# A change to a kernel

A Trainium2 kernel in raw Bass. Each change is traced through the code before it is run; then its result is given, and at the end why.

## The inputs

From the reference program:

~~~python
D_MODEL = 1024
BATCH = 1
SEQ = 512
DEPTH = 2
HEAD_DIM = 64
N_HEADS = 16
DIL_WINDOWS = (128, 512, 2048)
DIL_RATES = (1, 4, 16)
N_DIL = 3
N_KV_HEADS = 2
CMP_STRIDE = 16
CMP_LEN = 32
CMP_HIDDEN = 128
SEL_BLOCK = 64
N_SELECT = 16
SLIDE_WINDOW = 512
D_FF = 2816
Q_BLOCK = 128
ROPE_THETA = 10000.0
EPS = 1e-6
DEPTH_2 = 1
D_MIX = D_MODEL
D_LRU = D_MIX // 2
D_CONV = D_MIX - D_LRU
LRU_HEADS = 8
LRU_HEAD_DIM = D_LRU // LRU_HEADS
LRU_CONV_WIDTH = 4
LRU_C = 8.0
LRU_A_MIN = 0.9
LRU_A_MAX = 0.999
CONV_GROUPS = 8
CONV_GROUP_DIM = D_CONV // CONV_GROUPS
CONF_KERNEL = 31
PEER_HEADS = 8
PEER_N_KEYS = 128
PEER_N_EXPERTS = PEER_N_KEYS ** 2
PEER_D_QUERY = 256
PEER_HALF = PEER_D_QUERY // 2
PEER_TOPK = 16
PEER_BLOCK = 128
_drawn_inputs = setup_inputs
def setup_inputs(seed=0):
    out = dict(first_inputs(seed))
    for name, value in second_inputs(seed + 1).items():
        if name != "x":
            out[name + "_2"] = value
    return out
def setup_inputs(seed=0):
    import zlib
    import numpy as np
    out = dict(_drawn_inputs(seed))
    spreads = {}
    factors = {'a_q_gain': 6.881,
     'a_k_gain': 7.149,
     'kv_norm_g': 4.644,
     'kv_k_gain': 8.0,
     'b_q_gain': 8.0,
     'lru_b_rg_2': 36.591,
     'lru_b_ig_2': 7.661,
     'conf_norm_g_2': 13.964,
     'conf_norm_b_2': 15.289,
     'beta_lru_2': 17.473,
     'beta_conv_2': 18.682,
     'ffn_norm_g_2': 15.642,
     'final_norm_g_2': 8.694,
     'mix_norm_g_2': 2.744}
    for name, (base, spread) in spreads.items():
        noise = np.random.default_rng([zlib.crc32(name.encode()), seed]).standard_normal(out[name].shape)
        drawn = base * np.exp(spread * noise) if base else spread * noise
        out[name] = __import__('jax').numpy.asarray(drawn.astype(out[name].dtype))
    for name, factor in factors.items():
        out[name] = (out[name] * factor).astype(out[name].dtype)
    return out
~~~

## The kernel

This version passes the check below. Parts that the changes do not touch are left out, as marked.

~~~python
import concourse.bass as bass
import numpy as np
from concourse import mybir
from contextlib import ExitStack
F32 = mybir.dt.float32
F32R = mybir.dt.float32r
BF16 = mybir.dt.bfloat16
U32 = mybir.dt.uint32
ALU = mybir.AluOpType
ACT = mybir.ActivationFunctionType
AX = mybir.AxisListType
P = 128
T = 512
D = 1024
KT = D // P
# ... lines 16 to 22 left out
NB = T // P
# ... lines 24 to 39 left out
def scratch(k, ctx, name, shape, dt=F32):
    k.made += 1
    return ctx.enter_context(k.nc.sbuf_tensor(f"{name}_{k.made}", shape, dt))
def signals(k, ctx, prefix, names):
    made = {n: ctx.enter_context(k.nc.semaphore(prefix + n)) for n in names}
    ctx.callback(lambda: [k.nc.gpsimd.sem_clear(sem) for sem in made.values()])
    return made
# ... lines 47 to 63 left out
def split_hi(k, i, c):
    if isinstance(i, int) and i * 2 + c >= N_SLABS:
        return
    k.nc.scalar.wait_ge(k.raw_in[c % 2], 16 * (i + c // 2 + 1))
    k.nc.scalar.wait_ge(k.slab_used, 2 * i + c + 1)
    k.nc.scalar.activation(k.whi[:, c % 2, :], k.raw[:, c % 2, :], ACT.Copy).then_inc(k.hi_in, 1)
def split_lo(k, i, c):
# ... lines 71 to 74 left out
    nc.vector.tensor_tensor(k.wlo[:, c % 2, :], k.raw[:, c % 2, :], k.whi[:, c % 2, :].bitcast(F32),
                            ALU.subtract).then_inc(k.raw_free, 1)
def slab_ready(k, i, c):
    k.nc.tensor.wait_ge(k.raw_free, 2 * i + c + 3)
def mm3(k, out, slot, col, rhs_hi, rhs_lo, start, stop, m=P):
    mm = k.nc.tensor.matmul
    hi, lo = k.whi[:, slot, col:col + m], k.wlo[:, slot, col:col + m]
    mm(out, hi, rhs_hi, start=start, stop=False)
    mm(out, hi, rhs_lo, start=False, stop=False)
    return mm(out, lo, rhs_hi, start=False, stop=stop)
def mm3_moving(k, out, x_hi, x_lo, slot, col, n, start, stop):
    mm = k.nc.tensor.matmul
    hi, lo = k.whi[:, slot, col:col + n], k.wlo[:, slot, col:col + n]
    mm(out, x_hi, hi, start=start, stop=False)
    mm(out, x_hi, lo, start=False, stop=False)
    return mm(out, x_lo, hi, start=False, stop=stop)
def col(k, name, j=0, n=1):
    return k.cols[:, COL[name] + j:COL[name] + j + n]
ADA_RING = 4
class Ada:
    def __init__(self, k, ctx, base, ring=ADA_RING):
        self.ring, self.k, self.base = ring, k, base
        made = scratch(k, ctx, "ada_ring", [P, ring, D])
        self.slots = [made[:, j, :] for j in range(ring)]
        self.c = bank(k, 5, D)
        self.s = signals(k, ctx, "ada_", ("c", "used", "read", "cols"))
        self.slot_in = k.mini_in if base else k.init_in
        self.loaded = max(0, base - 2) * 2
# ... lines 103 to 107 left out
    def load(self, eng, d, i, m):
        eng.wait_ge(self.s["used"], 16 * i + m + 1)
# ... lines 110 to 113 left out
    def credit(self, ve):
        ve.sem_inc(self.s["used"], self.ring)
    def add(self, i, m):
        k, ve = self.k, self.k.nc.vector
        ve.wait_ge(self.slot_in[m % self.ring], 16 * (4 * i + self.loaded + m // self.ring + 1))
        slot = self.slots[m % self.ring]
        ve.scalar_tensor_tensor(slot, slot, 1.0, self.c, ALU.mult, ALU.mult,
                                accum_out=k.mod[:, bass.ds(16 * i + m + 8 * self.base, 1)]).then_inc(self.s["used"], 1)
    def columns(self, i, half):
        k, ve = self.k, self.k.nc.vector
        ve.wait_ge(self.s["used"], 16 * i + 8 * half + 8 + self.ring)
        at = bass.ds(16 * i + 8 * (half + self.base), KT)
        ve.tensor_tensor(k.mod[:, at], k.mod[:, at],
                         k.cols[:, bass.ds(16 * i + 8 * (half + self.base) + COL["b_ada"], KT)], ALU.add)\
            .then_inc(self.s["read"], 1)
    def gains(self, groups):
        k, ve = self.k, self.k.nc.vector
        ve.wait_ge(self.s["read"], groups)
        for g in range(self.base, self.base + groups):
            m = k.mod[:, 8 * g:8 * g + 8]
            if g in (9, 10):
                if g == 10:
                    ins = ve.scalar_tensor_tensor(k.gain[:, 48:56], m, 1.0, col(k, "kv_g", 0, 8), ALU.add, ALU.mult)
# ... lines 137 to 140 left out
            if kind == 1:
                ins = ve.scalar_tensor_tensor(k.gain[:, at:at + 8], m, 1.0, col(k, "norm_g", at, 8), ALU.add, ALU.mult)
# ... lines 143 to 145 left out
def stage_init(k, d):
    nc = k.nc
    with ExitStack() as ctx:
        par_in, const, ones = signals(k, ctx, "init_", ("par_in", "const", "ones")).values()
# ... lines 150 to 153 left out
        def _(sp):
# ... lines 155 to 158 left out
            sp.sem_inc(k.n["h"], KT)
# ... lines 160 to 176 left out
        def _(pe):
            pe.sem_inc(k.slab_used, 2)
            pe.wait_ge(ones, 1)
# ... lines 180 to 182 left out
        def _(ve):
            ve.sem_inc(k.raw_free, 2)
            ada.credit(ve)
            nc.vector.memset(k.eps[:], EPS)
            nc.vector.memset(k.ones[:], 1.0).then_inc(ones, 1)
# ... lines 188 to 201 left out
SUM_BANK = 7
def norm_square(k, act, n, t, ring, total=None):
    act.wait_ge(k.n["h"], KT * k.norms + n + 1)
    if total is None:
        if n > 1:
            act.wait_ge(k.n["summed"], KT * k.norms + n - 1)
    elif n > 2:
        act.wait_ge(k.n["summed"], KT * k.norms + n - 2)
    k.nc.scalar.activation(total if total is not None and n == 0 else ring[:, n % 2, :], k.h[:, t, :], ACT.Square)\
        .then_inc(k.n["sq"], 1)
def norm_add(k, ve, n, ring, total):
    ve.wait_ge(k.n["sq"], KT * k.norms + n + 1)
    if n > 1:
        ve.wait_ge(k.n["summed"], KT * k.norms + n - 1)
    k.nc.vector.tensor_tensor(total, total, ring[:, n % 2, :], ALU.add).then_inc(k.n["summed"], 1)
def unread_products(k, b, x, w, count):
    for _ in range(count):
        k.nc.tensor.matmul(bank(k, b), x, w, start=True, stop=True)
def norm_total(k, pe, total, rb=SUM_BANK):
    x, w = k.xh[:, 0, 0:P], k.xl[:, 0, :]
    pe.wait_ge(k.n["h"], KT * k.norms + 2)
    unread_products(k, 0, x, w, 7)
    pe.wait_ge(k.n["summed"], KT * k.norms + KT - 1)
    for b in range(NB):
        last = k.nc.tensor.matmul(bank(k, SUM_BANK, 1, b), total[:, b * P:(b + 1) * P], k.ones[:, 0:1],
                                  start=b == 0, stop=b == NB - 1)
    last.then_inc(k.n["summed"], 1)
    unread_products(k, 0, x, w, 3)
    norm_spread(k, pe, rb, k.norms + 1)
def norm_sum(k, pe, n, ring):
    pe.wait_ge(k.n["sq"], KT * k.norms + n + 1)
    for b in range(NB):
        last = k.nc.tensor.matmul(bank(k, SUM_BANK, 1, b), ring[:, n % 2, b * P:(b + 1) * P], k.ones[:, 0:1],
                                  start=n == 0 and b == 0, stop=n == KT - 1 and b == NB - 1)
    last.then_inc(k.n["summed"], 1)
def norm_warm(k, act):
    k.nc.scalar.activation(k.r4[:, 2, 0:1], k.ident[:, 0:1], ACT.Sqrt)
def norm_std(k, act):
    act.wait_ge(k.n["summed"], KT * k.norms + KT)
    k.nc.scalar.activation(k.r4[:, 0, :], bank(k, SUM_BANK, NB), ACT.Sqrt, scale=1.0 / D, bias=k.eps[:, 0:1])\
        .then_inc(k.n["std"], 1)
def norm_start(k, pe, f):
    pe.wait_ge(k.hi_in, f + 1)
    unread_products(k, 4, k.whi[:, f % 2, 0:P], k.whi[:, f % 2, 0:T], 5)
def norm_rinv(k, ve):
    V = k.nc.vector
    ve.wait_ge(k.n["std"], k.norms + 1)
    V.reciprocal(k.r4[:, 1, :], k.r4[:, 0, :]).then_inc(k.n["r4"], 1)
def norm_spread(k, pe, rb, norms):
    pe.wait_ge(k.n["r4"], norms)
    for b in range(NB):
# ... lines 253 to 266 stand in the diff
        if t > 1:
            ve.wait_ge(k.n["lo"], KT * k.heads + t - 1)
        src, r, dst = k.h[:, t, :], bank(k, rb), stage[:, t % 2, :]
        if permuted:
            src = src.rearrange("p (m r) -> p r m", r=4)
# ... lines 272 to 286 stand in the diff
    mm = k.nc.tensor.matmul
    pe.wait_ge(k.n["hi"], KT * k.heads + t + 1)
    for out, c in zip(outs, cols):
        mm(out, k.whi[:, slot, c:c + P], k.xh[:, t, :], start=t == 0, stop=False)
        mm(out, k.wlo[:, slot, c:c + P], k.xh[:, t, :], start=False, stop=False)
    norm_tile(k, pe, t)
    for out, c in zip(outs, cols):
        last = mm(out, k.whi[:, slot, c:c + P], k.xl[:, t, :], start=False, stop=t == KT - 1)
    return last
def mm3_tile_moving(k, pe, t, outs, slot, c, n):
    mm = k.nc.tensor.matmul
    pe.wait_ge(k.n["hi"], KT * k.heads + t + 1)
    for r, out in enumerate(outs):
        x = k.xh[:, t, r * P:(r + 1) * P]
        mm(out, x, k.whi[:, slot, c:c + n], start=t == 0, stop=False)
        mm(out, x, k.wlo[:, slot, c:c + n], start=False, stop=False)
    norm_tile(k, pe, t)
# ... lines 304 to 310 stand in the diff
    MINIS = ((0, 1, 2), (3, 4, 5), (6, 7))
    LAST = (7, 0, 1, 2, 3, 4, 5, 6)
    with ExitStack() as ctx:
        hh = scratch(k, ctx, "hid_hi", [P, FT, T], F32R)
        hl = scratch(k, ctx, "hid_lo", [P, FT, T], F32R)
        sil = scratch(k, ctx, "silu", [P, 2, T], F32)
        ada = None
# ... lines 318 to 323 stand in the diff
        def up_steps(eng, body):
            with eng.Fori(0, 3) as i:
                for c in range(6):
                    body(3 * i, c, i)
            for c in range(18, n_in):
                body(0, c, None)
        @blk.sync
        def _(sp):
            two_step(sp, n_in + n_out, lambda i, c: load_slab(k, sp, i, c), f + 2)
# ... lines 333 to 340 left out
        def _(act):
            def up(i, c, it):
                act.wait_ge(k.slab_used, 2 * i + f + c + 3)
                act.wait_ge(hid_lo, 2 * i + c + 1)
                nc.scalar.activation(sil[:, c % 2, :], bank(k, c % 2), ACT.Silu).then_inc(silu_ready, 1)
                act.wait_ge(prod_ready, 2 * i + c + 3)
                nc.scalar.activation(hh[:, bass.ds(2 * i + c, 1), :], sil[:, c % 2:c % 2 + 1, :],
                                     ACT.Copy).then_inc(hid_hi, 1)
                split_hi(k, i, f + c + 2)
            norm_high(k, act, sil, norm[1], None if f > 0 else lambda: split_hi(k, 0, f + 1))
            if ada:
                ada.silu_c(act)
            up_steps(act, up)
            two_step(act, n_out - 1, lambda i, c: split_hi(k, i, c), f + n_in + 2)
# ... lines 355 to 363 stand in the diff
            ve.sem_inc(hid_lo, 2)
            if ada:
                ada.credit(ve)
            def up(i, c, it):
                making = ada is not None and it is not None
                if making:
                    for m in MINIS[c % 3]:
                        ada.add(it, KT * (c // 3) + m)
                ve.wait_ge(silu_ready, 2 * i + c + 1)
                nc.vector.tensor_tensor(sil[:, c % 2, :], sil[:, c % 2, :], bank(k, 2 + c % 2),
                                        ALU.mult).then_inc(prod_ready, 1)
                ve.wait_ge(hid_hi, 2 * i + c + 1)
                nc.vector.tensor_tensor(hl[:, bass.ds(2 * i + c, 1), :], sil[:, c % 2:c % 2 + 1, :],
                                        hh[:, bass.ds(2 * i + c, 1), :].bitcast(F32), ALU.subtract).then_inc(hid_lo, 1)
# ... lines 378 to 380 left out
            norm_low(k, ve, sil, norm[0], norm[1], SUM_BANK, between=None if f > 0 else lambda: split_lo(k, 0, f + 1))
# ... lines 382 to 386 left out
            two_step(ve, n_out - 1, lambda i, c: split_lo(k, i, c), f + n_in + 2)
            if ada:
                ve.wait_ge(ada.s["cols"], 1)
            for n, m in enumerate(LAST):
                if n < KT - 1:
                    ve.wait_ge(y_ready, n + 1)
                else:
                    ve.wait_ge(k.slab_used, f + n_in + n_out + 2)
                nc.vector.scalar_tensor_tensor(k.h[:, m, :], bank(k, m), gate[:, m:m + 1], k.h[:, m, :],
# ... lines 396 to 405 stand in the diff
                slab_ready(k, i, f + c)
                pe.wait_ge(prod_ready, 2 * i + c + 1)
                for kt in range(KT if first else 0):
                    last = mm3_tile(k, pe, kt, [bank(k, c % 2), bank(k, 2 + c % 2)], (f + c) % 2,
                                    [kt * 256, kt * 256 + P])
                for half in range(0 if first else 2):
                    for kt in range(KT):
                        last = mm3(k, bank(k, 2 * half + c % 2), (f + c) % 2, kt * 256 + half * P, k.xh[:, kt, :],
                                   k.xl[:, kt, :], kt == 0, kt == KT - 1)
                last.then_inc(k.slab_used, 1)
            if f == 0 or name == "ffn10":
                norm_spread(k, pe, SUM_BANK, k.norms)
            else:
                norm_start(k, pe, f)
# ... lines 420 to 424 left out
            for c in range(18, n_in):
                up(0, c, None)
            def down(i, c, first=False, last_one=False):
                slab_ready(k, i, f + n_in + c)
                for n, m in enumerate((4, 5, 6, 7, 0, 1, 2, 3) if first else LAST if last_one else range(KT)):
                    if first and m == 4:
                        pe.wait_ge(hid_lo, 4)
                    if first and m == 5 and ada:
                        pe.wait_ge(ada.s["read"], 6)
                    if first and m == 0:
                        pe.wait_ge(hid_lo, FT + 2)
                    for r in range(2):
                        t = bass.ds(4 * i + 2 * c + r, 1)
                        last = mm3(k, bank(k, m), (f + n_in + c) % 2, r * D + m * P,
                                   hh[:, t, :].rearrange("p a t -> p (a t)"), hl[:, t, :].rearrange("p a t -> p (a t)"),
# ... lines 440 to 446 stand in the diff
            down(0, 0, first=True)
            two_step(pe, n_out - 2, down, 1)
            down(0, n_out - 1, last_one=True)
    k.heads += 1
    k.norms += 1
def bank(k, b, n=T, at=0):
    return k.ps[:, b * T + at:b * T + at + n]
def heads(ap, n=8):
    return ap.rearrange("p (h d) -> p h d", h=n)
def over_heads(ap, n=8):
    return ap.unsqueeze(1).to_broadcast([P, n, ap.shape[1]])
# ... lines 458 to 461 left out
def stage_project_dilated(k, d, hf, norm, qkT, vt, vw, mask):
    nc = k.nc
    f = FIRST["qkv"] + 18 * hf
    with ExitStack() as ctx:
# ... lines 466 to 476 left out
        def wait_proj(eng, g, c, r):
            if r < NB - 1:
                eng.wait_ge(s["proj"], 9 * g + 3 * c + r + 1)
            else:
                eng.wait_ge(k.slab_used, 6 * g + f + 2 * c + 1 + 3)
# ... lines 482 to 501 left out
        def _(pe):
            pe.sem_inc(s["tr"], 4)
            def group(g, first=False):
                for c in range(3):
                    for part in range(2):
                        slab_ready(k, 3 * g, f + 2 * c + part)
                        early = first and c == 0 and part == 0
# ... lines 509 to 524 left out
                        last.then_inc(k.slab_used, 1)
# ... lines 526 to 543 left out
        def _(act):
            act.sem_inc(s["trc"], 4)
            def group(g, first=False):
                for c in range(3):
                    if not (first and c == 0):
                        split_hi(k, 3 * g, f + 2 * c + 1)
                    if c > 0:
                        for r in range(NB):
                            act.wait_ge(s["tr"], 8 * g + 4 * (c - 1) + r + 5)
                            dst = qkT[:, c - 1, bass.ds(g, 1), :, r * P:(r + 1) * P].rearrange("p a h m -> p (a h) m")
                            nc.scalar.activation(dst, heads(bank(k, 4 + r), 4), ACT.Copy).then_inc(s["trc"], 1)
# ... lines 555 to 570 left out
        def _(ve):
            V = nc.vector
            ve.sem_inc(s["freed"], 4)
            def group(g, first=False):
                for c in range(3):
# ... lines 576 to 584 left out
                    gain = gains[:, bass.ds(g + 3 * c, 1), :]
# ... lines 586 to 588 left out
                    V.tensor_tensor(tab[:, :, 1, 32:64], rope[:, :, 1, 32:64],
                                    gain[:, :, 0:32].to_broadcast([P, NB, 32]), ALU.mult).then_inc(s["tab"], 1)
                    split_lo(k, 3 * g, f + 2 * c + 2)
                    ve.wait_ge(s["tab"], 2 * g + c + 1)
                    for r in range(NB + 1):
                        n = 8 * g + 4 * c + r
                        if r < NB:
                            ve.wait_ge(s["sq"], n + 1)
                            V.tensor_reduce(ss[:], heads(sq[:]), AX.X, ALU.add).then_inc(s["chain"], 1)
# ... lines 598 to 629 left out
def stage_attend_dilated(k, d, hf, qkT, vt, vw, mask):
    nc = k.nc
    U = 4 * NB
    with ExitStack() as ctx:
# ... lines 634 to 658 left out
        def _(pe):
# ... lines 660 to 676 left out
            def turn(u, h2):
                v = 2 * u + h2
                pe.wait_ge(s["scaled"], v + 1)
# ... lines 680 to 723 left out
        def _(act):
# ... lines 725 to 739 left out
            def high(p):
                act.wait_ge(s["pv0"], 2 * p + 2)
                A(out_hi(p), bank(k, 6 + p % 2), ACT.Copy).then_inc(s["high"], 1)
# ... lines 743 to 753 left out
        def _(ve):
# ... lines 755 to 765 left out
            def scaled(u, h2):
                v = 2 * u + h2
                ve.wait_ge(s["exp"], v + 1)
                V.reciprocal(w[:, u % 3, h2:h2 + 1], den[:, u % 3, h2:h2 + 1]).then_inc(s["w"], 1)
                ve.wait_ge(s["w"], v + 1)
                V.tensor_scalar(sm[:, u % 3, h2, :], sm[:, u % 3, h2, :], w[:, u % 3, h2:h2 + 1], None, ALU.mult)\
                    .then_inc(s["scaled"], 1)
            def low(p):
                ve.wait_ge(s["high"], p + 1)
                V.tensor_tensor(out_lo(p), bank(k, 6 + p % 2), out_hi(p).bitcast(F32), ALU.subtract).then_inc(s["o"], 1)
# ... lines 776 to 790 left out
def stage_out_projection(k, name, gate, permuted=False, attention=True, saved=False, lru=None, rb=SUM_BANK):
    nc = k.nc
    f = FIRST[name]
    with ExitStack() as ctx:
        ring = scratch(k, ctx, "norm_ring", [P, 3, T])
        total = ring[:, 2, :]
# ... lines 797 to 809 left out
        def _(pe):
# ... lines 811 to 814 left out
            if lru is not None:
                slab_ready(k, 0, f)
                for kt in (4, 5, 6, 7, 0, 1, 2, 3):
                    if kt < 4:
                        pe.wait_ge(s["lo"], kt + 1)
                    for half in range(2):
                        last = mm3(k, out(half), f % 2, kt * 256 + half * P, k.xh[:, kt, :], k.xl[:, kt, :],
                                   kt == 4, kt == 3)
                        if kt == 3:
                            last.then_inc(k.slab_used if half else s["y"], 1)
            for c in range(0 if lru is None else 1, 4):
                slab_ready(k, 0, f + c)
                for half in range(2):
                    m = 2 * c + half
                    if attention and m == 0:
                        pe.wait_ge(s["lo"], KT)
# ... lines 831 to 833 left out
                    last.then_inc(k.slab_used if half else s["y"], 1)
# ... lines 835 to 853 left out
        def _(ve):
# ... lines 855 to 858 left out
            def low(kt):
                ve.wait_ge(s["hi"], kt + 1)
                nc.vector.tensor_tensor(k.xl[:, kt, :], lru[:, kt, :], k.xh[:, kt, :].bitcast(F32), ALU.subtract)\
                    .then_inc(s["lo"], 1)
# ... lines 863 to 906 left out
def stage_shared_kv(k, d, mod):
# ... lines 908 to 910 left out
    with ExitStack() as ctx:
# ... lines 912 to 1023 left out
        def _(ve):
# ... lines 1025 to 1040 left out
            def norm(c, rows, squares, source, dest, stat, gain):
# ... lines 1042 to 1080 left out
def stage_project_nsa(k, d, norm, qT, gates, rs, kk, kc, vz, vcb, qs, causal, mcmp):
    nc = k.nc
    f = FIRST["wq"]
    with ExitStack() as ctx:
# ... lines 1085 to 1125 left out
        def _(gp):
# ... lines 1127 to 1131 left out
            for h in range(1, 4):
                own, _ = own_rows(h)
# ... lines 1134 to 1136 left out
        def _(pe):
# ... lines 1138 to 1151 left out
            for c in range(2):
                for part in range(2):
                    slab_ready(k, 0, f + 2 * c + part)
                    early = c == 0 and part == 0
# ... lines 1156 to 1188 left out
        def _(act):
# ... lines 1190 to 1198 left out
            for c in range(2):
                if c == 1:
# ... lines 1201 to 1208 left out
                    own, _ = own_rows(0)
# ... lines 1210 to 1233 left out
        def _(ve):
# ... lines 1235 to 1242 left out
            for c in range(2):
# ... lines 1244 to 1246 left out
                if c == 0:
                    ve.wait_ge(s["keys_hi"], 1)
                    V.tensor_tensor(kc[0:HD, 1, :], kcp[:].rearrange("p v n -> p (v n)"), kc[0:HD, 0, :].bitcast(F32), ALU.subtract)
                    V.tensor_tensor(kk[0:HD, 1, :], kT.rearrange("p b v t -> p (b v t)"), kk[0:HD, 0, :].bitcast(F32),
                                    ALU.subtract).then_inc(s["keys_lo"], 1)
                    ve.wait_ge(s["tab"], 1)
                for r in range(NB):
# ... lines 1254 to 1256 left out
                    V.tensor_reduce(ss[:, r, 8 * c:8 * c + 8], heads(sq[:]), AX.X, ALU.add).then_inc(s["red"], 1)
# ... lines 1258 to 1261 left out
                    rope_mul(V, raw, heads(a[:]), heads(b[:]), tab[:, r, 0, :], tab[:, r, 1, :]).then_inc(s["mul"], 1)
                    ve.wait_ge(s["mul"], n + 1)
                    ve.sem_inc(s["freed"], 1)
# ... lines 1265 to 1271 left out
            own, other = own_rows(0)
# ... lines 1273 to 1275 left out
def stage_attend_nsa(k, d, qT, gates, rs, kk, kc, vz, vcb, qs, causal, mcmp):
    nc = k.nc
    NC, G, PAIRS = 32, 2 * NH, NH // 2
    with ExitStack() as ctx:
# ... lines 1280 to 1309 left out
        def queries(h):
            own, other = own_rows(h)
            return own, other, qT[own, :, h // 2, :]
        @blk.gpsimd
        def _(gp):
            for h in range(4, NH):
                own, _, src = queries(h)
                gp.wait_ge(s["s"], item(4 * ((h - 4) // 2) + 2 + h % 2, 3) + 1)
                gp.wait_ge(s["s"], item_c((h - 4) // 2) + 1)
                nc.gpsimd.tensor_copy(qs[own, h % 4, :, :], src).then_inc(s["qhi"], 1)
        @blk.tensor
        def _(pe):
# ... lines 1322 to 1349 left out
            def turn(g, c):
                if c == 0:
                    pe.wait_ge(s["scaled"], g + 1)
# ... lines 1353 to 1384 left out
            for g in range(-4, G + 1):
                ahead, now, turned = g + 4 < G, 0 <= g < G, 0 <= g + 1 < G
# ... lines 1387 to 1414 left out
        def _(act):
# ... lines 1416 to 1426 left out
            def scale_last(g):
                at, n = span(3)
                act.wait_ge(s["w"], g + 1)
                A(sm[:, g % 4, at:at + n], sm[:, g % 4, at:at + n], ACT.Copy, scale=w[:, g % 2, 3:4]).then_inc(s["scaled3"], 1)
            def copy(g, c):
# ... lines 1432 to 1435 left out
                A(pt_at(g, c, 0, WIDTH[c]), bank(k, 2 + n % 4, WIDTH[c]), ACT.Copy).then_inc(s["copied"], 1)
            def copy_c(p):
# ... lines 1438 to 1441 left out
                A(ptc[:, p % 2, :], k.ps[0:2 * NC, (2 + n % 4) * T:(3 + n % 4) * T], ACT.Copy).then_inc(s["copied"], 1)
            def out_high(p):
                act.wait_ge(s["pvc"], p + 1)
                act.wait_ge(s["pv2"], 2 * p + 2)
                A(k.xh[:, p, :], bank(k, 6 + p % 2), ACT.Copy).then_inc(s["xh"], 1)
# ... lines 1447 to 1465 left out
        def _(ve):
# ... lines 1467 to 1488 left out
            def scale(g, b):
# ... lines 1490 to 1493 left out
                if b == 2:
                    last.then_inc(s["scaled"], 1)
            def staged(h):
                own, other, src = queries(h)
# ... lines 1498 to 1501 left out
            def shifted_c(p):
# ... lines 1503 to 1508 left out
                V.tensor_tensor(c, bank(k, u % 2, 2 * NB * NC).rearrange("p (b h n) -> p b h n", b=NB, h=2),
                                mcmp[:].unsqueeze(2).to_broadcast([P, NB, 2, NC]), ALU.add).then_inc(s["maxed"], 1)
# ... lines 1511 to 1521 left out
            def scaled_c(p):
# ... lines 1523 to 1535 left out
                V.tensor_tensor(groups, groups, wc[:].rearrange("p b h -> p (b h)").unsqueeze(2)
                                .to_broadcast([P, 2 * NB, NC]), ALU.mult).then_inc(s["cscaled"], 1)
            def out_low(p):
                ve.wait_ge(s["xh"], p + 1)
                V.tensor_tensor(k.xl[:, p, :], bank(k, 6 + p % 2), k.xh[:, p, :].bitcast(F32), ALU.subtract).then_inc(s["o"], 1)
            for g in range(-4, G):
                scaling, ahead, compressed = 0 <= g + 2 < G, g + 4 < G, g % 4 == 3 and g + 1 < G
# ... lines 1543 to 1586 left out
TAPS, MARGIN = 31, 15
# ... lines 1588 to 1595 left out
    V = k.nc.vector
# ... lines 1597 to 1604 left out
def log_sigmoid(k, ve, ls, mx):
    V = k.nc.vector
    n = [0]
    def step(ins):
        n[0] += 1
        ins.then_inc(mx["lam"], 1)
        ve.wait_ge(mx["lam"], n[0])
# ... lines 1612 to 1617 left out
    step(V.tensor_scalar(acc, q2, 1.0 / 17, 1.0 / 15, ALU.mult, ALU.add))
    for c in (13, 11, 9, 7, 5, 3, 1):
        step(V.tensor_tensor(acc, acc, q2, ALU.mult))
        step(V.tensor_scalar(acc, acc, 1.0 / c, None, ALU.add))
    step(V.tensor_tensor(acc, acc, q, ALU.mult))
    step(V.tensor_scalar(m, col(k, "lam", 0, 8), 0.0, 8.0, ALU.min, ALU.mult))
    step(V.scalar_tensor_tensor(m, acc, -16.0, m, ALU.mult, ALU.add))
def lru_conv(k, ve, mx, z, xc):
    V = k.nc.vector
    for t in range(4):
        V.tensor_scalar(xc[:, t, :], z[:, 8 + t, :], col(k, "lconv_w", 8 + t), col(k, "lconv_b", t), ALU.mult, ALU.add)\
            .then_inc(mx["xc"], 1)
    for n, (tap, to, at, size) in enumerate(((0, 2, 0, T - 2), (1, 1, 0, T - 1), (3, 0, 1, T - 1))):
        for t in range(4):
            ve.wait_ge(mx["xc"], 4 * n + t + 1)
            V.scalar_tensor_tensor(xc[:, t, to:to + size], z[:, 8 + t, at:at + size], col(k, "lconv_w", 4 * tap + t),
                                   xc[:, t, to:to + size], ALU.mult, ALU.add).then_inc(mx["xc"], 1)
def stage_mixer_in(k, d, norm, z, glu, acc, diag, xc, ls, consts, mx):
    nc = k.nc
# ... lines 1637 to 1643 stand in the diff
            two_step(sp, 8, lambda i, c: load_slab(k, sp, i, c), f + 2)
            for dst, name in consts:
                sp.dma_start(dst[:], d[name]).then_inc(mx["const"], 16)
        @blk.tensor
        def _(pe):
            def step(i, c, first=False):
                slab_ready(k, i, f + c)
                pe.wait_ge(s["read"], 2 * i + c + 1)
                for kt in range(KT if first else 0):
                    last = mm3_tile(k, pe, kt, [bank(k, 2 * (c % 2)), bank(k, 2 * (c % 2) + 1)], (f + c) % 2,
                                    [kt * 256, kt * 256 + P])
                for half in range(0 if first else 2):
                    for kt in range(KT):
# ... lines 1657 to 1665 stand in the diff
            def step(i, c):
                if c > 0:
                    split_hi(k, i, f + c + 1)
                act.wait_ge(k.slab_used, 2 * i + f + c + 3)
# ... lines 1670 to 1681 stand in the diff
            for c in range(4, 8):
                step(0, c)
                for tap in range(8 * (c - 4), min(8 * (c - 3), TAPS)):
                    nc.scalar.activation(diag[:, tap, :], k.ident[:], ACT.Copy, scale=col(k, "cconv_w", 4 * tap + 3))
        @blk.vector
        def _(ve):
# ... lines 1688 to 1700 stand in the diff
            for n in range(EARLY[0]):
                conv_tap(k, ve, mx, glu, acc, n)
            split_lo(k, 0, f + 6)
            for n in range(EARLY[0], EARLY[1]):
                conv_tap(k, ve, mx, glu, acc, n)
            split_lo(k, 0, f + 7)
            ve.wait_ge(s["read"], 8)
            lru_conv(k, ve, mx, z, xc)
            split_lo(k, 0, f + 8)
            for n in range(EARLY[1], EARLY[2]):
                conv_tap(k, ve, mx, glu, acc, n)
    k.heads += 1
def stage_mixer(k, d, norm):
    nc = k.nc
    with ExitStack() as ctx:
        z = scratch(k, ctx, "mx_z", [P, 16, T])
        y = scratch(k, ctx, "mx_y", [P, 8, T])
        with ExitStack() as both:
# ... lines 1719 to 1724 left out
            glu = scratch(k, both, "cv_glu", [P, 4, T + 2 * MARGIN])
# ... lines 1726 to 1733 left out
def stage_branches(k, z, y, glu, acc, diag, xc, wgt, gones, rows, sel, ls, mx):
    nc = k.nc
    with ExitStack() as ctx:
# ... lines 1737 to 1751 left out
        def _(pe):
            mm = nc.tensor.matmul
            pe.wait_ge(mx["const"], 64)
            for n in range(16):
                dr, j, t = n // 8, n // 4 % 2, n % 4
                if n >= 6:
                    pe.wait_ge(s["gate"], n - 5)
                mm(bank(k, n % 6), wgt[:, dr, j, t, :], xc[:, t, :], start=True, stop=True).then_inc(s["mm"], 1)
# ... lines 1760 to 1767 left out
            pe.wait_ge(s["gate"], 16)
            for i, t in enumerate(CONV_ORDER):
# ... lines 1770 to 1775 left out
                mm(bank(k, i), gones[:], acc[:, t, :], start=True, stop=True).then_inc(s["mean"], 1)
# ... lines 1777 to 1786 left out
            for i in range(4):
                mm(bank(k, i), rows[:, i, :], turned, start=True, stop=True).then_inc(s["bc"], 1)
# ... lines 1789 to 1810 left out
        def _(act):
            A = nc.scalar.activation
            for n in range(16):
                dr, j, t = n // 8, n // 4 % 2, n % 4
                act.wait_ge(s["mm"], n + 1)
                A((fac if j == 0 else inp)[dr][:, t, :], bank(k, n % 6), ACT.Sigmoid,
                  bias=col(k, "b_rg" if j == 0 else "b_ig", 4 * dr + t)).then_inc(s["gate"], 1)
            act.wait_ge(s["gate"], 16)
# ... lines 1819 to 1840 left out
            A(acc[:, 3, :], bank(k, 7), ACT.Identity, bias=col(k, "cconv_b", 3)).then_inc(s["acc3"], 1)
            A(z[:, 12:16, :], z[:, 12:16, :], ACT.Gelu_apprx_tanh).then_inc(s["g"], 1)
            norm_warm(k, act)
            for i, t in enumerate(CONV_ORDER):
                act.wait_ge(s["cen"], i + 1)
                A(glu[:, i, 0:T], acc[:, t, :], ACT.Square).then_inc(s["csq"], 1)
# ... lines 1847 to 1851 left out
            A(turned, bank(k, 5)[0:8, :], ACT.Copy).then_inc(s["turn"], 1)
            act.wait_ge(s["var"], 4)
            for i, t in enumerate(CONV_ORDER):
# ... lines 1855 to 1858 left out
                A(glu[:, i, 0:T], y[:, 4 + t, :], ACT.Square).then_inc(s["ysq"], 1)
# ... lines 1860 to 1865 left out
            def high(t):
                act.wait_ge(s["scaled"], t + 1)
                A(k.xh[:, 4 + t, :], y[:, 4 + t, :], ACT.Copy).then_inc(s["hi"], 1)
# ... lines 1869 to 1875 left out
        def _(ve):
# ... lines 1877 to 1880 left out
            def gated(dr):
                ve.wait_ge(s["gate"], 8 * dr + 8)
# ... lines 1883 to 1905 left out
            def scaled(t):
                ve.wait_ge(s["spc"], 1)
                V.scalar_tensor_tensor(y[:, 4 + t, :], y[:, 4 + t, :], col(k, "beta_c", t), bank(k, CONV_SPREAD),
                                       ALU.mult, ALU.mult).then_inc(s["scaled"], 1)
            def low(t):
                ve.wait_ge(s["hi"], t + 1)
                V.tensor_tensor(k.xl[:, 4 + t, :], y[:, 4 + t, :], k.xh[:, 4 + t, :].bitcast(F32), ALU.subtract)
# ... lines 1913 to 1985 left out
def peer_order(pq, u):
    made = [pq[0]]
# ... lines 1988 to 1990 left out
def stage_peer(k, d, norm, out):
    nc = k.nc
    f = FIRST["peer"]
    NG = TD // 32
    PAIRS = 4 * 16 + 12 * 4
    with ExitStack() as ctx:
# ... lines 1997 to 2027 left out
        with ExitStack() as part:
            sb = into(part)
            ai = sb("px_ai", [P, 2, 2, TD])
            gt = sb("px_g", [P, 2, NG, 4, 32])
            pd = sb("px_pd", [P, 2, TD])
            gh, gl = sb("px_gh", [P, 2, 2, TD], F32R), sb("px_gl", [P, 2, 2, TD], F32R)
            sq, ot, gain = sb("px_sq", [P, D]), sb("px_o", [P, 2, D]), sb("px_gain", [P, D])
# ... lines 2035 to 2055 left out
        def value_steps(eng, body, between=None):
# ... lines 2057 to 2069 left out
        def free_act(sp, j):
            sp.wait_ge(s["act_out"], 16 * j + 16)
            sp.sem_inc(s["act_free"], 1)
# ... lines 2073 to 2075 left out
        def free_gates(sp, m):
            sp.wait_ge(s["g_out"], 16 * m + 16)
            sp.sem_inc(s["g_free"], 1)
        @blk.sync
        def _(sp):
# ... lines 2081 to 2083 left out
            sp.sem_inc(s["act_free"], 2)
            sp.sem_inc(s["g_free"], 2)
# ... lines 2086 to 2169 left out
        def keys_of(pe, h, j, i, n, between=None):
# ... lines 2171 to 2187 left out
        def values(pe, h, j, first=False, final=False):
# ... lines 2189 to 2191 left out
            for r in ((2, 0, 1) if first else range(NBD)):
# ... lines 2193 to 2195 left out
                for dh in range(2):
                    for half in range(2):
                        at = half * D + dh * T
                        hi, lo = gh[:, j % 2, half, tok], gl[:, j % 2, half, tok]
# ... lines 2200 to 2208 left out
        def _(pe):
            pe.sem_inc(s["ug"], 4)
            pe.sem_inc(s["mm"], 4)
# ... lines 2212 to 2234 left out
            def step(i, n):
                keys_of(pe, 4 * i, SPREAD_AT + n, 4 * i, f + 8 + SPREAD_AT + n, lambda half: gate_tokens(pe, i, 2 * n + half))
            def last_step(n):
                def between(half):
# ... lines 2239 to 2258 left out
        def _(act):
# ... lines 2260 to 2315 left out
            for j in PLAIN:
                split_hi(k, 0, f + 8 + j + 1)
                if j == PLAIN[1]:
                    act.wait_ge(s["ht3"], 1)
                    A(h_tok[:, NBD, :], bank(k, 6, D), ACT.Copy).then_inc(s["htc3"], 1)
                    exps(0, 7)
                gelus(0, j, 0, f + 8 + j)
            for j in range(3):
                act.wait_ge(s["tr"], j + 1)
                A(st[:, j, :], bank(k, 4 + j, TD), ACT.Copy).then_inc(s["st"], 1)
            A(minus_g[:], bank(k, 6, TD), ACT.Copy, scale=-1.0).then_inc(s["st"], 1)
            A(minus_i[:], bank(k, 4, TD), ACT.Copy, scale=-1.0).then_inc(s["st"], 1)
            act.wait_ge(s["st"], 5)
            act.sem_inc(s["act_a"], 1)
# ... lines 2330 to 2338 left out
            def step(i, n):
                at = 4 * i, SPREAD_AT + n, 4 * i, f + 8 + SPREAD_AT + n
                split_hi(k, 4 * i, f + 8 + SPREAD_AT + n + 1)
                for half in range(2):
                    gelu(*at, half)
                    gates_of(i, 2 * n + half)
# ... lines 2345 to 2354 left out
            for half in range(2):
                tail(0, TAIL_AT + half)
                for r in range(NBD):
# ... lines 2358 to 2360 left out
                    A(h_tok[:, r, T * half:T * half + T], bank(k, 4 + r), ACT.Copy).then_inc(s["htc"], 1)
# ... lines 2362 to 2380 left out
        def _(ve):
            V = nc.vector
            made = [0]
            def link(i, c, ins):
                made[0] += 1
                ins.then_inc(s["ch"], 1)
                ve.wait_ge(s["ch"], STEPS * (2 * i + c + 2) + made[0])
            tiles = [(r, h) for r in range(NB) for h in range(2)]
# ... lines 2389 to 2463 left out
            def one_hots(i, q, at_i):
                if at_i is not None:
                    ve.wait_ge(s["mm"], at_i)
# ... lines 2467 to 2472 left out
            def products(h, j):
                V.wait_ge(a_in[j % 2], 16 * h + 16 * (j // 2) + 16)
                for half in range(2):
                    if half == 0 and not (isinstance(h, int) and 2 * h + j < 1):
                        V.wait_ge(s["lo"], 4 * h + 2 * j)
                    gv = gt[:, (j // 2) % 2, :, 2 * (j % 2) + half, :]
                    V.tensor_tensor(pd[:, half, :].rearrange("p (g t) -> p g t", g=NG),
                                    ai[:, j % 2, half, :].rearrange("p (g t) -> p g t", g=NG), gv, ALU.mult)\
                        .then_inc(s["prod"], 1)
# ... lines 2482 to 2497 left out
            def lows(h, j):
                for half in range(2):
                    V.wait_ge(s["hi"], 4 * h + 2 * j + half + 1)
                    V.tensor_tensor(gl[:, j % 2, half, :], pd[:, half, :], gh[:, j % 2, half, :].bitcast(F32),
                                    ALU.subtract).then_inc(s["lo"], 1)
            ve.sem_inc(s["ch"], 2 * STEPS)
# ... lines 2504 to 2522 left out
            ve.sem_inc(s["chained"], 1)
# ... lines 2524 to 2531 left out
            def step(i, n):
                split_lo(k, 4 * i, f + 8 + SPREAD_AT + n + 1)
                for q in range(2):
                    one_hots(i, 2 * n + 4 + q, 16 * i + 2 * n + q + 5)
                for m in range(OPS_SPREAD):
                    dot(8 * OPS_SPREAD // WIDE, i, OPS_SPREAD * n + m)
# ... lines 2538 to 2601 left out
            ve.wait_ge(s["gain"], 16)
# ... lines 2603 to 2659 left out
def build(nc, d, out):
    k = Kit()
    k.nc = nc
    k.made = 0
    with ExitStack() as ctx:
        def sb(name, shape, dt=F32):
            return ctx.enter_context(nc.sbuf_tensor(name, shape, dt))
        k.cols = sb("cols", [P, N_COLS])
        k.mod = sb("mod", [P, COLS["b_ada"]])
        k.gain = sb("gain", [P, 56])
        k.gate = sb("gate", [P, 48])
        k.ident = sb("ident", [P, P])
        k.ones = sb("ones", [P, 8])
# ... lines 2673 to 2676 left out
        k.xh = sb("x_hi", [P, KT, T], F32R)
        k.xl = sb("x_lo", [P, KT, T], F32R)
# ... lines 2679 to 2689 left out
        k.slab_used = ctx.enter_context(nc.semaphore("slab_used"))
        k.norms = k.heads = 0
        k.n = {n: ctx.enter_context(nc.semaphore("norm_" + n)) for n in
               ("h", "sq", "summed", "std", "r4", "r", "scaled", "hi", "lo")}
# ... lines 2694 to 2700 left out
        def ga(l, s):
            return k.gain[:, 24 * l + 8 * s:24 * l + 8 * s + 8], k.mod[:, shift_of(l, s):shift_of(l, s) + 8]
        def gt(l, s):
            return k.gate[:, 24 * l + 8 * s:24 * l + 8 * s + 8]
        stages = [
            lambda: stage_init(k, d),
            lambda: stage_ffn(k, "ffn00", ga(0, 0), gt(0, 0), d, 2),
            lambda: stage_dilated(k, d, ga(0, 1), gt(0, 1)),
            lambda: stage_ffn(k, "ffn01", ga(0, 2), gt(0, 2), d, 8),
# ... lines 2710 to 2716 stand in the diff
        for stage in stages:
            stage()
def layouts(np, x, c, norm_g, w_ada, b_ada, ffn_w_in, ffn_w_out, a_w_qkv, a_q_gain, a_k_gain, a_w_o, kv_norm_g,
            w_ada_kv, b_ada_kv, w_kv, kv_k_gain, cmp_pos, phi_w1, phi_w2, b_w_qg, b_q_gain, b_w_o, mix_norm_g_2,
            w_in_2, lru_conv_w_2, lru_conv_b_2, lru_w_rg_2, lru_b_rg_2, lru_w_ig_2, lru_b_ig_2, lru_lambda_2,
            conf_conv_w_2, conf_conv_b_2, conf_norm_g_2, conf_norm_b_2, beta_lru_2, beta_conv_2, w_out_2,
            ffn_norm_g_2, peer_w_q_2, peer_sub_keys_2, peer_u_2, peer_v_2, final_norm_g_2):
    f = np.float32
    def tiles(v):
# ... lines 2726 to 2733 left out
    def put(name, a, at=0):
# ... lines 2735 to 2780 left out
~~~

## The check

Each version is built for the chip and then run in the instruction-level simulator with its race detector on. The run must end, and the outputs must be finite and agree with the reference within bounds. A version can fail by a data race, a semaphore race, a deadlock, NaN or inf, wrong values, a read of memory that it has not written, or a refusal by the build. The simulator fills memory that was never written with NaN and refuses most reads of bytes that still belong to an earlier tile.

## Change 1, to the kernel above

~~~diff
--- before.py
+++ after.py
@@ -253,14 +253,16 @@
         last = k.nc.tensor.matmul(bank(k, rb, P, b * P), k.r4[:, 1, b:b + 1].to_broadcast([P, P]), k.ident[:],
                                   start=True, stop=True)
     last.then_inc(k.n["r"], 1)
-def norm_high(k, act, stage, shift, between=None):
-    for t in range(KT):
+IN_OLD = range(2)
+IN_NEW = range(2, KT)
+def norm_high(k, act, stage, shift, between=None, tiles=range(KT)):
+    for t in tiles:
         act.wait_ge(k.n["scaled"], KT * k.heads + t + 1)
         k.nc.scalar.activation(k.xh[:, t, :], stage[:, t % 2, :], ACT.Identity,
                                bias=0.0 if shift is None else shift[:, t:t + 1]).then_inc(k.n["hi"], 1)
         if t == 2 and between:
             between()
-def norm_low(k, ve, stage, gain, shift, rb, permuted=False, between=None):
+def norm_low(k, ve, stage, gain, shift, rb, permuted=False, between=None, tiles=range(KT)):
     V = k.nc.vector
     ve.wait_ge(k.n["r"], k.heads + 1)
     def scaled(t):
@@ -272,15 +274,50 @@
             r = r.rearrange("p (m r) -> p r m", r=4)
             dst = dst.rearrange("p (r m) -> p r m", r=4)
         V.scalar_tensor_tensor(dst, src, gain[:, t:t + 1], r, ALU.mult, ALU.mult).then_inc(k.n["scaled"], 1)
-    scaled(0)
-    for t in range(KT):
-        if t + 1 < KT:
+    scaled(tiles[0])
+    for t in tiles:
+        if t + 1 in tiles:
             scaled(t + 1)
         ve.wait_ge(k.n["hi"], KT * k.heads + t + 1)
         V.scalar_tensor_tensor(k.xl[:, t, :], stage[:, t % 2, :], 0.0 if shift is None else shift[:, t:t + 1],
                                k.xh[:, t, :].bitcast(F32), ALU.add, ALU.subtract).then_inc(k.n["lo"], 1)
         if t == 4 and between:
             between()
+class Early:
+    def __init__(self, k, ctx, gain, order, f, banks, own):
+        self.k, self.gain, self.order, self.f, self.banks = k, gain, order, f, banks
+        made = scratch(k, ctx, "early_x", [P, 2, KT, T], F32R) if own else None
+        self.xh, self.xl = (made[:, 0], made[:, 1]) if own else (k.xh, k.xl)
+        self.s = signals(k, ctx, "early_", ("hi", "lo", "used"))
+    def high(self, act, n):
+        k, m = self.k, self.order[n]
+        act.wait_ge(k.n["h"], KT * k.norms + n + 1)
+        k.nc.scalar.activation(self.xh[:, m, :], k.h[:, m, :], ACT.Copy, scale=self.gain[:, m:m + 1])\
+            .then_inc(self.s["hi"], 1)
+    def low(self, ve, n):
+        k, m = self.k, self.order[n]
+        ve.wait_ge(self.s["hi"], n + 1)
+        k.nc.vector.scalar_tensor_tensor(self.xl[:, m, :], k.h[:, m, :], self.gain[:, m:m + 1],
+                                         self.xh[:, m, :].bitcast(F32), ALU.mult, ALU.subtract).then_inc(self.s["lo"], 1)
+    def products(self, pe, total, rb, sums_at, spread_at):
+        k, mm = self.k, self.k.nc.tensor.matmul
+        slab_ready(k, 0, self.f)
+        for n, m in enumerate(self.order):
+            if n == sums_at:
+                pe.wait_ge(k.n["summed"], KT * k.norms + KT - 1)
+                for b in range(NB):
+                    last = mm(bank(k, SUM_BANK, 1, b), total[:, b * P:(b + 1) * P], k.ones[:, 0:1],
+                              start=b == 0, stop=b == NB - 1)
+                last.then_inc(k.n["summed"], 1)
+            if n == spread_at:
+                norm_spread(k, pe, rb, k.norms + 1)
+            pe.wait_ge(self.s["lo"], n + 1)
+            for half, b in enumerate(self.banks):
+                last = mm3(k, bank(k, b), self.f % 2, m * 256 + half * P, self.xh[:, m, :], self.xl[:, m, :],
+                           n == 0, n == KT - 1)
+            last.then_inc(k.slab_used if n == KT - 1 else self.s["used"], 1)
+        if spread_at == KT:
+            norm_spread(k, pe, rb, k.norms + 1)
 def norm_tile(k, pe, t):
     pe.wait_ge(k.n["lo"], KT * k.heads + t + 1)
 def mm3_tile(k, pe, t, outs, slot, cols):
@@ -304,7 +341,7 @@
     for r, out in enumerate(outs):
         last = mm(out, k.xl[:, t, r * P:(r + 1) * P], k.whi[:, slot, c:c + n], start=False, stop=t == KT - 1)
     return last
-def stage_ffn(k, name, norm, gate, d=None, ada_base=None):
+def stage_ffn(k, name, norm, gate, d=None, ada_base=None, early_gain=None):
     nc = k.nc
     f = FIRST[name]
     n_in, n_out = FT, FT // 2
@@ -318,6 +355,7 @@
         if ada_base is not None:
             ada = Ada(k, ctx, ada_base)
         total = ada.slots[0][:, 0:T] if ada else scratch(k, ctx, "norm_total", [P, T])[:]
+        early = None if early_gain is None else Early(k, ctx, early_gain, LAST, f + n_in + n_out, (0, 1), False)
         silu_ready, prod_ready, hid_hi, hid_lo, y_ready = signals(
             k, ctx, "ffn_", ("silu", "prod", "hid_hi", "hid_lo", "y")).values()
         blk = ctx.enter_context(nc.Block(no_gpsimd_drain=True))
@@ -355,9 +393,16 @@
             norm_warm(k, act)
             for n, m in enumerate(LAST):
                 norm_square(k, act, n, m, sil, total)
-            if f > 0:
+                if early:
+                    early.high(act, n)
+                    if n == 4:
+                        split_hi(k, 0, f + n_in + n_out + 1)
+            if f > 0 and not early:
                 split_hi(k, 0, f + n_in + n_out + 1)
             norm_std(k, act)
+            if early:
+                act.wait_ge(early.s["used"], 3)
+                norm_high(k, act, sil, None, tiles=IN_OLD)
         @blk.vector
         def _(ve):
             ve.sem_inc(prod_ready, 2)
@@ -396,10 +441,16 @@
                                                ALU.mult, ALU.add).then_inc(k.n["h"], 1)
                 if n > 1:
                     norm_add(k, ve, n - 1, sil, total)
+                if early and n > 0:
+                    early.low(ve, n - 1)
             norm_add(k, ve, KT - 1, sil, total)
+            if early:
+                early.low(ve, KT - 1)
             norm_rinv(k, ve)
             if name in ("ffn01", "ffn11"):
                 split_lo(k, 0, f + n_in + n_out + 1)
+            if early:
+                norm_low(k, ve, sil, early_gain, None, SUM_BANK, tiles=IN_OLD)
         @blk.tensor
         def _(pe):
             def up(i, c, it, first=False):
@@ -440,7 +491,10 @@
                                    first and r == 0, last_one and r == 1)
                     if last_one:
                         last.then_inc(y_ready if n < KT - 1 else k.slab_used, 1)
-                if last_one:
+                if last_one and early:
+                    pe.wait_ge(k.n["h"], KT * k.norms + 3)
+                    early.products(pe, total, SUM_BANK, KT - 1, KT)
+                elif last_one:
                     norm_total(k, pe, total)
                 else:
                     last.then_inc(k.slab_used, 1)
@@ -1637,7 +1691,7 @@
     f = FIRST["win"]
     with ExitStack() as ctx:
         sig = scratch(k, ctx, "mi_sig", [P, 4, T])
-        s = signals(k, ctx, "mi_", ("read", "sig", "pad", "glu"))
+        s = signals(k, ctx, "mi_", ("z0", "rcopy", "read", "sig", "pad", "glu"))
         blk = ctx.enter_context(nc.Block(no_gpsimd_drain=True))
         @blk.sync
         def _(sp):
@@ -1657,9 +1711,8 @@
                         last = mm3(k, bank(k, 2 * (c % 2) + half), (f + c) % 2, kt * 256 + half * P, k.xh[:, kt, :],
                                    k.xl[:, kt, :], kt == 0, kt == KT - 1)
                 last.then_inc(k.slab_used, 1)
-            norm_start(k, pe, f)
-            step(0, 0, True)
-            step(0, 1)
+            step(0, 1, True)
+            pe.wait_ge(s["z0"], 1)
             two_step(pe, 6, step, 2)
         @blk.scalar
         def _(act):
@@ -1670,12 +1723,13 @@
                 nc.scalar.activation(z[:, bass.ds(4 * i + 2 * c, 2), :],
                                      bank(k, 2 * (c % 2), 2 * T).rearrange("p (a t) -> p a t", a=2), ACT.Copy)\
                     .then_inc(s["read"], 1)
-            act.sem_inc(s["read"], 2)
-            norm_high(k, act, sig, norm[1])
+            act.sem_inc(s["read"], 3)
+            nc.scalar.activation(sig[:, 3, :], bank(k, SUM_BANK), ACT.Copy).then_inc(s["rcopy"], 1)
+            norm_high(k, act, sig, norm[1], tiles=IN_NEW)
             nc.scalar.activation(ls[:, 0, :], col(k, "lam", 0, 8), ACT.Abs).then_inc(mx["ex"], 1)
             act.wait_ge(mx["ex"], 1)
             nc.scalar.activation(ls[:, 1, :], ls[:, 0, :], ACT.Exp, scale=-1.0).then_inc(mx["ex"], 1)
-            for c in range(4):
+            for c in range(1, 4):
                 step(0, c)
             act.wait_ge(s["read"], 6)
             nc.scalar.activation(sig[:], z[:, 4:8, :], ACT.Sigmoid).then_inc(s["sig"], 1)
@@ -1688,13 +1742,18 @@
             V = nc.vector
             V.memset(glu[:, :, 0:MARGIN], 0.0)
             V.memset(glu[:, :, MARGIN + T:], 0.0).then_inc(s["pad"], 1)
-            norm_low(k, ve, sig, norm[0], norm[1], SUM_BANK)
+            norm_low(k, ve, sig, norm[0], norm[1], SUM_BANK, tiles=IN_NEW)
+            ve.wait_ge(k.slab_used, f + 3)
+            ve.wait_ge(s["rcopy"], 1)
+            V.tensor_tensor(z[:, 0:2, :], bank(k, 0, 2 * T).rearrange("p (a t) -> p a t", a=2),
+                            sig[:, 3:4, :].to_broadcast([P, 2, T]), ALU.mult).then_inc(s["z0"], 1)
             split_lo(k, 0, f + 2)
             log_sigmoid(k, ve, ls, mx)
             for c in range(3, 5):
                 split_lo(k, 0, f + c)
             split_lo(k, 0, f + 5)
             ve.wait_ge(s["sig"], 1)
+            ve.wait_ge(s["z0"], 1)
             V.tensor_tensor(glu[:, :, MARGIN:MARGIN + T], z[:, 0:4, :], sig[:], ALU.mult).then_inc(s["glu"], 1)
             ve.wait_ge(s["pad"], 1)
             ve.wait_ge(s["glu"], 1)
@@ -2710,7 +2769,7 @@
             lambda: stage_shared_kv(k, d, (k.gain[:, 48:56], k.mod[:, 72:80])),
             lambda: stage_ffn(k, "ffn10", ga(1, 0), gt(1, 0), d, 14),
             lambda: stage_nsa(k, d, ga(1, 1), gt(1, 1)),
-            lambda: stage_ffn(k, "ffn11", ga(1, 2), gt(1, 2)),
+            lambda: stage_ffn(k, "ffn11", ga(1, 2), gt(1, 2), early_gain=col(k, "mix_g", 0, 8)),
             lambda: stage_mixer(k, d, (col(k, "mix_g", 0, 8), None)),
             lambda: stage_peer(k, d, (col(k, "ffn_g", 0, 8), None), out),
         ]
~~~

### Trace

1. The diff, in order.
 - `norm_high`/`norm_low` gain `tiles`. `IN_OLD` is tiles 0, 1 and `IN_NEW` is 2..7.
 - `Early` adds semaphores `hi`, `lo`, `used`. `own=False` makes it use `k.xh`/`k.xl`, and its products go to banks 0, 1.
 - `stage_ffn` builds `Early` with order `LAST` and slab f+n_in+n_out (call it g).
 - The ffn scalar tail interleaves `early.high`, moves `split_hi(g+1)` to n == 4, and adds `norm_high(..., IN_OLD)` on `sil`.
 - The ffn vector tail adds `early.low` and `norm_low(..., IN_OLD)` reading bank 7.
 - The ffn tensor tail replaces `norm_total` by a wait on `h` and `early.products`.
 - `stage_mixer_in` drops chunk 0's matmuls, adds `z0`, `rcopy` and `sig[:, 3]`, and credits `read` with 3.
 - `build` passes `early_gain` for ffn11 only.

2. Do the early products overwrite banks 0 and 1 while the residual still reads them? The residual order is `LAST` = 7, 0, 1, ..., 6. PE does `pe.wait_ge(k.n["h"], KT * k.norms + 3)`, so residuals for m = 7, 0, 1 have completed and banks 0, 1 have been read. Bank 7 was read at n = 0. That wait closes it.

3. Slab readiness: `slab_ready(k, 0, g)` wants raw_free ≥ g+3. With initial credit 2, that is split_lo of slab g. `two_step(ve, n_out - 1, ..., f + n_in + 2)` covers slabs f+n_in+2 to f+n_in+n_out = g, before the residual loop. The moved `split_hi(k, 0, g+1)` waits slab_used ≥ g+2, which the last down's n = 7 increment gives (2 + g). PE's last down waits on nothing that ACT does after n == 4, so no cycle forms there.

4. Early operands. `high` for n = 0 waits h ≥ 8·norms+1, which follows y_ready, which follows every `up` matmul that read `k.xh`; the Trainium skill's TensorE page says matmuls complete in program order. `low(n)` waits `hi` ≥ n+1, and PE waits `lo` ≥ n+1 before tile n. An ACTIVATE may take a [128,1] scale, so `scale=self.gain[:, m:m + 1]` is legal.

5. Ring and sums. Vector runs residual n, norm_add(n-1), low(n-1). Square 3 wants `summed` ≥ 8·norms+1, given by norm_add(1), issued after residual 2. At PE n = 7 the wait is summed ≥ 8·norms+7: seven adds, n = 1..7, so it is met. The PE sum adds the eighth, which `norm_std` needs. No stall.

6. Overwriting xh[0], xh[1]: `act.wait_ge(early.s["used"], 3)` covers n = 0, 1, 2, that is m = 7, 0, 1. Those tiles' products are finished before `norm_high` rewrites them.

7. What counts do the tail's `norm_high` and `norm_low` wait on? They use `k.heads`. In `stage_ffn` the only printed increments, `k.heads += 1` and `k.norms += 1`, stand after the `with` block. Let H be the value while ffn11 is built. Its own opening norm already used H: `norm_low(k, ve, sil, norm[0], norm[1], SUM_BANK, ...)` and the full `norm_high(k, act, sil, norm[1], ...)` ran t = 0..7. By the tail, `r` ≥ H+1 and `scaled`, `hi`, `lo` are all 8H+8.

8. Now the tail with H.
 - `norm_low` does `ve.wait_ge(k.n["r"], k.heads + 1)`, i.e. r ≥ H+1, already true from the opening norm. The new spread brings `r` to H+2, which nobody in this stage waits for.
 - `scaled(0)` then reads `bank(k, 7)`.
 - Meanwhile PE does `norm_spread(k, pe, rb, k.norms + 1)`, released by the same reciprocal's r4 increment, and writes bank 7 in four matmuls.
 Between the reciprocal and that read, vector has only `split_lo(k, 0, g+1)`, whose printed part signals `raw_free` and whose other lines are left out. Its waits concern slabs. Could it order the read after the spread? Slab g's slab_used increment comes from the last product, issued before the spread, so even that wait would not cover the spread.
 So the vector read of bank 7 and the PE write of it are unordered. The Trainium skill's PSUM page calls two engines on one bank and quadrant at once a collision.

9. The same stale base on ACT: `norm_high` t = 0 waits scaled ≥ 8H+1, already true. ACT therefore reads `sil[:, 0, :]` after `norm_std` and `used`, while vector writes it in `scaled(0)` only after `norm_rinv`. Nothing orders the two. Vector's `hi` ≥ 8H+1 is also already met, so its read of `xh[:, 0, :]` is not ordered with ACT's write. Tile 1 behaves alike: 8H+2 against 8H+8.

10. Could `k.heads` be H+1 at that point? A change inside the ACT builder would shift the VE builder's opening norm and PE's `mm3_tile`, which read the same variable, and `Early` never touches it. The mixer counts from H+1 with `IN_NEW`: `hi` ≥ 8(H+1)+3 for t = 2, which needs the two tail increments to belong to base H+1. The total counts add up; only the tail's waits are eight (one for `r`) too low.

11. Mixer, briefly. Chunk 1 uses banks 2, 3, and the wait on `z0` precedes chunk 2 in banks 0, 1. `sig[:, 3]` is apart from slots 0, 1, and the Sigmoid over all of `sig` follows read ≥ 6 = 3 + chunks 1..3; chunk 2's matmuls follow `z0`, so the multiply has read slot 3 by then. `glu` waits `z0`. The `read` credit 3 matches the missing chunk 0. No fault appears here.

12. Weighing: the counts let every engine proceed, so no hang is expected. The unordered accesses in steps 8 and 9 exist on every schedule: ACT's read of `sil` against vector's write, and vector's read of bank 7 against PE's spread. Wrong or stale values would follow, but the race detector should meet the unordered pair first. The forecast is a data race in ffn11's tail.

Verdict before the run: it fails with a data race (chance of passing: 4 in 100).

### Result

The version failed with a data race.

~~~text
RaceCondition: Single-core race (core 0)
WRITE(silu_106) without proper synchronization with prior op READ(silu_106) which is Activation instruction #1114, but this WRITE is only synchronized with Activation instructions through #1113.
Prior Instruction I-16184 : ACT Activation wait:S[norm_scaled]>=49 out=[dt.float32r@x_hi_set:[[4096, 128], [1, 512]]] in=[dt.float32@silu_106_set:[[1024, 128], [1, 512]], 0, 1, 0] func=ActivationFunctionType.Identity  update:S[norm_hi]++1
Current Instruction I-16439 : DVE TensorScalarPtr wait:S[norm_r]>=7 out=[dt.float32@silu_106_set:[[1024, 128], [1, 512]]] in=[dt.float32@h_set:[[4096, 128], [1, 512]], dt.float32@cols_set+216:[[420, 128], [1, 1]], dt.float32@ps_set+3584:[[4096, 128], [1, 512]]] op0=AluOpType.mult reverse0=False op1=AluOpType.mult reverse1=False apply_transpose=False is_tensor_scalar_addr=False is_scalar_tensor_tensor=True is_tensor_tensor_scan=False negate_second_output=False  update:S[norm_scaled]++1
~~~

## Trying a fix

Steps 7 to 9 found it. `norm_scaled`>=49 is 8·6+1 and `norm_r`>=7 is 6+1, so H is 6. The ACT read and DVE write of `silu_106` are the tail's tile 0; both waits were met by the opening norm. The tail must count from H+1 on both engines.

~~~diff
--- before.py
+++ after.py
@@ -403,5 +403,7 @@
             if early:
                 act.wait_ge(early.s["used"], 3)
+                k.heads += 1
                 norm_high(k, act, sil, None, tiles=IN_OLD)
+                k.heads -= 1
         @blk.vector
         def _(ve):
@@ -451,5 +453,7 @@
                 split_lo(k, 0, f + n_in + n_out + 1)
             if early:
+                k.heads += 1
                 norm_low(k, ve, sil, early_gain, None, SUM_BANK, tiles=IN_OLD)
+                k.heads -= 1
         @blk.tensor
         def _(pe):
~~~

DVE now waits for r >= 8, which only the new spread gives, then ACT waits for scaled >= 57 and 58, and DVE for hi >= 57 and 58. The spread waits for neither tail norm, so no cycle forms. The restored count leaves PE and the mixer unchanged. A hidden fault in the mixer is the main risk: its `rcopy` and `norm_low` both read bank 7 unordered, a collision hazard on the chip, though two reads are unlikely to count as a data race. Chance of passing: 86 in 100.

The patched version failed with a data race.

~~~text
PsumBankConflict: PSUM bank conflict (core 0): DVE READ(ps) and the earlier Activation READ(ps) both use PSUM bank 7, partitions 0-31, and nothing orders them: the earlier instruction is Activation instruction #1116 and engine DVE is only synchronized with Activation instructions through #1115. Two engines may not access one 2048-byte PSUM bank within the same 32-partition quadrant at the same time, reads included and whether or not their bytes overlap (here partitions 0-127 on Activation and 0-127 on DVE): the bank is one single-ported RAM per partition and the hardware does not arbitrate. On trn2 the NEFF runs to completion and NRT reports TRAINIUM_NC_ERROR_TYPE_PSUM_COLLISION (NRT_EXEC_COMPLETED_WITH_ERR, code 1004), a colliding read can return corrupted data and a colliding Activation or DVE write is mostly dropped; measured for every pairing of a PE write, an Activation read or write and a DVE read or write in one block, clean across quadrants and across banks. Order the two with a semaphore wait, or put them on different banks. (neuron-cc's scheduler fences such pairs, in a pas
~~~

### A second try, on top of the first

The first fault is gone: the message no longer names `silu_106`, and a fault that it hid now shows. It is cut at "in a pas". Both engines read PSUM bank 7, ACT by instruction #1116, while DVE is synchronized only through #1115. The former race made the tail's tile 0 #1114, so tile 1 is #1115 and #1116 is the mixer's copy `bank(k, SUM_BANK)` into `sig[:, 3, :]`, which signals `rcopy`. DVE enters `norm_low(..., tiles=IN_NEW)`, whose `scaled(2)` reads bank 7 after r >= 8, already true, and waits for `rcopy` only after all six tiles. The change added that copy, so step 11 missed this pair. The repair can finish the copy before DVE's first read; moving the `rcopy` wait ahead of `norm_low` does so and still guards `sig[:, 3:4, :]` for the multiply.

~~~diff
--- before.py
+++ after.py
@@ -1747,7 +1747,7 @@
             V.memset(glu[:, :, 0:MARGIN], 0.0)
             V.memset(glu[:, :, MARGIN + T:], 0.0).then_inc(s["pad"], 1)
+            ve.wait_ge(s["rcopy"], 1)
             norm_low(k, ve, sig, norm[0], norm[1], SUM_BANK, tiles=IN_NEW)
             ve.wait_ge(k.slab_used, f + 3)
-            ve.wait_ge(s["rcopy"], 1)
             V.tensor_tensor(z[:, 0:2, :], bank(k, 0, 2 * T).rearrange("p (a t) -> p a t", a=2),
                             sig[:, 3:4, :].to_broadcast([P, 2, T]), ALU.mult).then_inc(s["z0"], 1)
~~~

ACT issues the copy before its own `norm_high`, with no wait on DVE before it, so the earlier wait forms no cycle. Every mixer read of bank 7 by DVE now follows the copy. The other pairs look apart: chunk 1 is in banks 2 and 3, DVE reads 0 and 1, and chunk 2 waits for `z0`. Left-out lines and the untested early product's values remain the risk, and it is modest. Chance of passing: 86 in 100.

The patched version passed the check.

The passing run confirms both repairs together: the ffn tail's waits past the opening norm's counts, and `rcopy` ahead of the mixer's `norm_low`. The patched version was not run on a chip. It cures the faults and gives up the overlap of `norm_low` with ACT's copy. Making the copy on DVE would also separate the reads. The first try's "two reads are unlikely to count as a data race" is false: they were refused.

## Why change 1 failed

The deciding rule comes from the code: a cumulative wait that is meant for a new use must exceed what earlier uses posted. Before the change, in the printed lines, the opening norms alone called these helpers, once per value of `heads`.

The second rule is the Trainium skill's, on its PSUM page: two engines may not use one bank and quadrant at once, reads included. Before the change, the printed mixer opening had no ACT read of the spread's bank.

A chip would be harmed by the first fault (not run): only semaphores order the engines, so ACT can convert stale `sil`, and DVE can meet PE in bank 7. By the second, either read may return wrong data.

The trace in hindsight. The trace's forecast was right. Steps 7 and 9 decided it, and step 9 names the pair of the first message.

Step 11 is false in "No fault appears here": the second run reported the mixer's two unordered reads of bank 7, which the first fault had hidden.

Step 8's fault, bank 7 read against PE's spread, is closed in the patched version by the wait for `r` ≥ 8. Step 8 touched left-out lines of `split_lo`. The first message settles the value of `heads`.

To carry over. When a helper that waits on cumulative counts is called a second time before its base counter advances, compare each wait value with what the first call already posted. When a PSUM access is added or moves to another engine, list the other engines' accesses to that bank, reads included.
